# A change to a kernel

A Trainium2 kernel in raw Bass. Each change is traced through the code before it is run; then its result is given, and at the end why.

## The inputs

From the reference program:

~~~python
D_MODEL = 2048
BATCH = 1
SEQ = 256
DEPTH = 2
CHUNK = 64
EPS = 1e-6
M_HEADS = 8
M_DV = D_MODEL // 2 // M_HEADS
M_DK = M_DV // 2
M_CONV = 4
G_HEADS = 4
G_DV = D_MODEL // 2 // G_HEADS
G_DK = G_DV // 2
G_RANK = 16
G_TAU = 16.0
S5_GROUP = 16
S5_GROUPS = D_MODEL // S5_GROUP
S5_STATE = 64
D_FF = ((8 * D_MODEL) // 3 + 127) // 128 * 128
FFN_CONV = 3
M_QK = M_HEADS * M_DK
M_V = M_HEADS * M_DV
G_QK = G_HEADS * G_DK
G_V = G_HEADS * G_DV
SPLITS = (M_QK, M_QK, M_V, M_V, M_HEADS, M_HEADS, G_QK, G_QK, G_V, G_V, G_RANK)
SPLIT_IDX = tuple(np.cumsum(SPLITS)[:-1].tolist())
IN_WIDTH = sum(SPLITS)
MIX_WIDTH = M_V + G_V
N_EVEN = (DEPTH + 1) // 2
N_ODD = DEPTH // 2
kernel_name = "hybrid_mlstm_gla_s5_streaming_encoder"
~~~

The reference program's inputs, by name, type and shape:

~~~text
x: float32 [1, 256, 2048]
norm_mix: float32 [2, 2048]
norm_ffn: float32 [2, 2048]
ffn_w_up: float32 [2, 2048, 11008]
ffn_conv_w: float32 [2, 3, 11008]
ffn_conv_b: float32 [2, 11008]
ffn_w_down: float32 [2, 5504, 2048]
norm_final: float32 [2048]
w_in: float32 [1, 2048, 6176]
m_conv_w: float32 [1, 4, 1024]
m_conv_b: float32 [1, 1024]
m_b_igate: float32 [1, 8]
m_b_fgate: float32 [1, 8]
m_head_norm: float32 [1, 1024]
g_w_gate: float32 [1, 16, 512]
g_b_gate: float32 [1, 512]
g_head_norm: float32 [1, 1024]
w_out: float32 [1, 2048, 2048]
s5_lambda_re: float32 [1, 128, 64]
s5_lambda_im: float32 [1, 128, 64]
s5_log_dt: float32 [1, 128]
s5_b_re: float32 [1, 128, 64, 16]
s5_b_im: float32 [1, 128, 64, 16]
s5_c_re: float32 [1, 128, 16, 64]
s5_c_im: float32 [1, 128, 16, 64]
s5_d: float32 [1, 2048]
s5_w_glu: float32 [1, 2048, 2048]
s5_b_glu: float32 [1, 2048]
~~~

## The kernel

This version passes the check below. Parts that the changes do not touch are left out, as marked.

~~~python
import math
from contextlib import ExitStack, contextmanager
import concourse.bass as bass
from concourse import mybir
P = 128
D = 2048
L = 256
KT = D // P
FF = ((8 * D) // 3 + P - 1) // P * P
FT = FF // P
EPS = 1e-6
# ... lines 12 to 17 stand in the diff
T5 = 4
C5 = L // T5
SLOTS = 4
Y_PARTS = [(0, 4), (4, 8), (8, 12), (12, 14), (14, 16)]
BT = 8
BW = BT * P
RING = 4
LEAD = 2
DOWN_BLOCKS = [8, 7, 7, 7, 7, 7]
ROT_FREE = 19
IN_TILES = 49
B_IN, B_OUT = 0, 2 * IN_TILES
B_UP0 = B_OUT + 2 * KT
# ... lines 31 to 36 left out
Q_OUT = IN_TILES - KT
Q_UP0 = Q_OUT + KT
Q_DN0 = Q_UP0 + 2 * FT
Q_GLU = Q_DN0 + KT
Q_UP1 = Q_GLU + KT
Q_DN1 = Q_UP1 + 2 * FT
N_UP0 = Q_OUT - 1
N_GLU = N_UP0 + 2 * FT
N_UP1 = N_GLU + KT
COLS = {}
_at = 0
for _name, _n in (("g_mix0", KT), ("g_ffn0", KT), ("g_mix1", KT), ("g_ffn1", KT), ("g_final", KT),
# ... lines 49 to 55 stand in the diff
class Chain:
    def __init__(self, eng, sem):
        self.eng, self.sem, self.n, self.off = eng, sem, 0, 0
# ... lines 59 to 63 left out
    def loop(self, start, end, per):
        n0 = self.n
        with self.eng.Fori(start, end) as i:
            self.off = per * (i - start)
            yield i
            assert self.n - n0 == per, f"{self.n - n0} steps in the body"
        self.n, self.off = n0 + per * (end - start), 0
def hybrid_encoder(nc, t, out):
    f32, f32r, i32, u32 = mybir.dt.float32, mybir.dt.float32r, mybir.dt.int32, mybir.dt.uint32
    ACT, ALU = mybir.ActivationFunctionType, mybir.AluOpType
    V, A, G, TE = nc.vector, nc.scalar, nc.gpsimd, nc.tensor
    MUL, ADD, SUB, MAX, MIN = ALU.mult, ALU.add, ALU.subtract, ALU.max, ALU.min
    ctx = ExitStack()
    with ctx:
        def sem(name):
            return ctx.enter_context(nc.semaphore(name))
# ... lines 80 to 88 left out
        hi = sb("hi", [P, RING, BW], f32r)
        lo = sb("lo", [P, RING, BW], f32r)
# ... lines 91 to 100 left out
        xx = sb("xx", [P, KT, 2, L], f32r)
        xh, xl = xx[:, :, 0, :], xx[:, :, 1, :]
        par = sb("par", [P, NCOLS])
        ident = sb("ident", [P, P])
        ones = sb("ones", [P, P])
        strip = sb("strip", [P, 2 * HEADS - 1])
        ssq = sb("ssq", [P, L])
        sqt = sb("sqt", [P, L])
        rstd = sb("rstd", [P, L])
        sqt_root = sb("sqt_root", [P, L])
        ut = sb("ut", [P, 2, 4, L])
# ... lines 112 to 114 left out
        tab = sb("tab", [P, 3, 2 * L])
# ... lines 116 to 125 left out
        with ExitStack() as phase:
            gqk = ph("gqk", [P, 2 * G_HEADS, L])
            mqk = ph("mqk", [P, 8, L])
            vals = ph("vals", [P, 2, KT * P])
            gates = ph("gates", [P, KT, L])
            nt = ph("nt", [P, KT, L])
            decay = ph("decay", [P, G_HEADS, L])
            xk = ph("xk", [P, 2, G_HEADS, L])
            at = ph("at", [P, G_HEADS, 3, P])
# ... lines 135 to 152 left out
        psum = [ctx.enter_context(nc.psum_tensor(f"bank{i}", [P, 512], f32)) for i in range(8)]
        acc = psum[0:2]
        pb = psum[2:8]
        def col(name, j=0, n=P):
            return par[0:n, COLS[name] + j:COLS[name] + j + 1]
        ones_l = ones[:, 0:1].broadcast_to([P, L])
        sq = cgv[:, :, :].rearrange("p a b -> p (a b)")
        flat = ut[:, :, :, :].rearrange("p a b t -> p (a b t)")
        rows = flat[0:M_HEADS, 2 * L:].rearrange("p (a t) -> p a t", t=L)
        xe = flat[:, 0:6 * P].rearrange("p (s m t) -> p s m t", s=2, m=3)
        st = flat[:, 6 * P:12 * P].rearrange("p (s m t) -> p s m t", s=2, m=3)
        pt_t = ut[:, 0, 0:2, :].rearrange("p a b -> p (a b)")
        bd = th[:, :, :].rearrange("p a b -> p (a b)").rearrange("p (s m d c) -> p s m d c", s=2, m=4, d=2)
# ... lines 166 to 172 stand in the diff
        fin = uu[:, :, :, :, :].rearrange("p q m k c -> p (q m k c)").rearrange("p (k t) -> p k t", k=KT)
        ych = uu
        turned_back = [x.rearrange("p a b -> p (a b)").rearrange("p (a z m c) -> p a z m c", a=2, z=2, m=4)
                       for x in (ut[:, 0, :, :], tab[:, 1:3, :])]
        xo = ut[:, 1, :, :].rearrange("p a b -> p (a b)").rearrange("p (s z m c) -> p s z m c", s=2, z=2, m=4)
        by_cos = (cgv[:, :, :].rearrange("p a (m c) -> p a m c", m=4),
                  tab[:, 0, :].rearrange("p (a m c) -> p a m c", a=2, m=4))
        by_sin = [acc[o][:, :].rearrange("p (a m c) -> p a m c", a=2, m=4) for o in range(2)]
        rdat = lowt[:, :, :].rearrange("p s (m c) -> p s m c", m=4)
        states = pb[2:5]
        rr5 = rstd[:, 0:C5]
        def tiles(x, k0, k1):
            return x[:, k0:k1, :].rearrange("p k (j c) -> p j k c", j=T5)
        z5 = nt[:, 2:8, :].rearrange("p a b -> p (a b)").rearrange("p (n m) -> p n m", m=PAIRS)
# ... lines 187 to 195 left out
        hi_done, lo_done, block_used = sem("hi_done"), sem("lo_done"), sem("block_used")
        tile_read = sem("tile_read")
        low_done, conv_new = sem("low_done"), sem("conv_new")
        gate_new, glu_new = sem("gate_new"), sem("glu_new")
# ... lines 200 to 215 left out
        rows_new, em_new, a_turned, a_t_new = sem("rows_new"), sem("em_new"), sem("a_turned"), sem("a_t_new")
        v_staged, v_copied = sem("v_staged"), sem("v_copied")
        gla_x, gla_e, gla_qk = sem("gla_x"), sem("gla_e"), sem("gla_qk")
        gla_mm, gla_copied = sem("gla_mm"), sem("gla_copied")
        nm_bc, xe_new, e_new, e_masked = sem("nm_bc"), sem("xe_new"), sem("e_new"), sem("e_masked")
        s_done, st_new, num_done, num_read = sem("s_done"), sem("st_new"), sem("num_done"), sem("num_read")
# ... lines 222 to 227 stand in the diff
        x_zero = sem("x_zero")
        x_done, x_read, in_new = sem("x_done"), sem("x_read"), sem("in_new")
        r_new, q_new, xo_new = sem("r_new"), sem("q_new"), sem("xo_new")
# ... lines 231 to 233 left out
        def place(b0, n, j):
            return (b0 + j) % RING, (b0 + j) // RING + 1, n // RING
        def act_split(a, b0, n, i, js):
            for j in js:
                s, first, per = place(b0, n, j)
                a.wait_ge(raw_full[s], 16 * first + 16 * per * i)
                if b0 + j >= RING or not isinstance(i, int):
                    a.wait_ge(block_used, b0 + j - RING + 1 + n * i)
                A.activation(hi[:, s, :], raw[:, s, :], ACT.Copy).then_inc(hi_done, 1)
        def dve_split(v, b0, n, i, js):
            for j in js:
                s, _, _ = place(b0, n, j)
                v.wait_ge(hi_done, b0 + j + 1 + n * i)
                V.tensor_tensor(lo[:, s, :], raw[:, s, :], hi[:, s, :].bitcast(f32),
                                SUB).then_inc(lo_done, 1)
        def pe_tile(p, b0, n, i, j0, q, q_i, blocks, x2, ready):
            bank = acc[q % 2]
            if q >= 2:
                p.wait_ge(tile_read, q - 1 + q_i)
            k, total = 0, sum(blocks)
            for m, nk in enumerate(blocks):
                s, _, _ = place(b0, n, j0 + m)
                p.wait_ge(lo_done, b0 + j0 + m + 1 + n * i)
                ready(k + nk)
                for x in range(nk):
                    w = slice(x * P, x * P + P)
                    if k == 0:
                        TE.matmul(bank[:, :], hi[:, s, w], x2[:, k, :, :], start=True, stop=False)
                        last = TE.matmul(bank[:, L:], lo[:, s, w], x2[:, k, 0, :], start=False, stop=False)
                    else:
                        TE.matmul(bank[:, L:], lo[:, s, w], x2[:, k, 0, :], start=False, stop=False)
                        last = TE.matmul(bank[:, :], hi[:, s, w], x2[:, k, :, :], start=False,
                                         stop=k == total - 1)
                    k += 1
                last.then_inc(block_used, 1)
        def low_half(a, q, used, **kw):
            a.wait_ge(block_used, used)
            A.activation(lowt[:, q % 2, :], acc[q % 2][:, L:], ACT.Copy, **kw).then_inc(low_done, 1)
# ... lines 272 to 274 left out
        def pool_squares(g, chain, n, q0, new=tile_read):
# ... lines 276 to 283 left out
            G.tensor_tensor(ssq[:, :], ssq[:, :], sqt[:, :], ADD).then_inc(ssq_ready, 1)
            g.wait_ge(ssq_ready, n - 1)
        def pe_norm(p, n):
            p.wait_ge(ssq_ready, n - 1)
            TE.matmul(pb[5][:, 0:L], ones[:, :], ssq[:, :], start=True, stop=True).then_inc(norm_sum, 1)
        def act_norm(a, n):
            a.wait_ge(norm_sum, n)
            A.activation(sqt_root[:, :], pb[5][:, 0:L], ACT.Sqrt, bias=col("eps"),
                         scale=1.0 / D).then_inc(norm_root, 1)
# ... lines 293 to 295 left out
        def dve_scaled(v, n, gain):
            for q in range(4):
# ... lines 298 to 302 left out
                last.then_inc(u_new, 1)
# ... lines 304 to 306 left out
        def dve_low(v, n, q):
            v.wait_ge(xh_new, 4 * (n - 1) + q + 1)
            V.tensor_tensor(xl[:, 4 * q:4 * q + 4, :], ut[:, q % 2, :, :],
                            xh[:, 4 * q:4 * q + 4, :].bitcast(f32), SUB).then_inc(xl_new, 1)
        def act_high(a, n):
            for q in range(4):
                a.wait_ge(u_new, 4 * (n - 1) + q + 1)
                A.activation(xh[:, 4 * q:4 * q + 4, :], ut[:, q % 2, :, :], ACT.Copy).then_inc(xh_new, 1)
        block = ctx.enter_context(nc.Block())
        @block.sync
        def _(sp):
# ... lines 318 to 320 left out
            sp.dma_start(par[:, :], t["par"]).then_inc(params_in, 16)
            sp.dma_start(wg, t["g_w_gate"]).then_inc(gate_in, 16)
            def fetch(b0, n, i, j, src, width):
                s, _, _ = place(b0, n, j)
                if b0 + j >= RING or not isinstance(i, int):
                    sp.wait_ge(lo_done, b0 + j - RING + 1 + n * i)
# ... lines 327 to 442 left out
        def _(g):
# ... lines 444 to 535 left out
            for m in range(8):
# ... lines 537 to 543 left out
                G.tensor_tensor(v[:, :, 1, :], b[:, :, 1, :], mid, SUB).then_inc(gla_x, 1)
# ... lines 545 to 550 left out
            def turns(n, m0, m1):
# ... lines 552 to 554 left out
                gr, gi = (rho[:, 0, part, pr].unsqueeze(2).broadcast_to([P, m1 - m0, n]) for part in range(2))
# ... lines 556 to 560 left out
                G.tensor_tensor(rot_c[:, pr, n:2 * n], w[:, 0], w[:, 1], SUB)
                return G.tensor_tensor(rot_s[:, pr, n:2 * n], w[:, 2], w[:, 3], ADD)
            def next_unit():
                gr, gi = rho[:, 0, 0, :], rho[:, 0, 1, :]
                G.tensor_tensor(rtmp[:, 0, :], gr, gr, MUL)
                G.tensor_tensor(rtmp[:, 1, :], gi, gi, MUL)
# ... lines 567 to 573 stand in the diff
                G.tensor_scalar(x[:, :, 1], rho[:, 1, part, :], 1.0, None, MUL)
                ins = G.tensor_scalar(rho[:, 0, part, :], rho[:, 1, part, :], 1.0, None, MUL)
            chain(ins)
# ... lines 577 to 579 left out
            for i in range(KT):
                g.wait_ge(tile_read, Q_OUT + 1 + i)
                chain(G.tensor_tensor(sqt[:, :], h[:, i, :], h[:, i, :], MUL))
                if i == 0:
                    chain(G.tensor_scalar(ssq[:, :], sqt[:, :], 1.0, None, MUL))
                else:
                    ins = G.tensor_tensor(ssq[:, :], ssq[:, :], sqt[:, :], ADD)
# ... lines 587 to 600 left out
            g.wait_ge(block_used, B_DN0)
# ... lines 602 to 636 left out
            def tile_squares(kt):
                g.wait_ge(tile_read, Q_DN0 + 1 + kt)
# ... lines 639 to 670 left out
        def _(a):
            chain = Chain(a, act_chain)
            for q in range(4):
# ... lines 674 to 676 left out
                A.activation(ut[:, q % 2, :, :], h[:, 4 * q:4 * q + 4, :], ACT.Square).then_inc(sq_new, 1)
# ... lines 678 to 686 left out
            A.activation(rows[:, 2, :], rows[:, 2, :], ACT.Ln, bias=col("one", n=M_HEADS)).then_inc(ln_done, 1)
            with a.Fori(0, 4) as i:
                for m in range(2):
                    act_split(a, B_IN + 4, 4, i, range(2 * m, 2 * m + 2))
                    low_half(a, 1 + m, B_IN + 4 + 2 * m + 4 * i,
                             scale=par[:, bass.ds(COLS["gqk_scale"] + 2 * i + m, 1)])
            def tanh_of_conv(i, m):
                a.wait_ge(conv_new, 1 + m + 2 * i)
                A.activation(th[:, m, :], cg[:, :], ACT.Tanh, scale=0.5).then_inc(tanh_done, 1)
            def conv_tile(i, m):
                act_split(a, B_IN + 20, 4, i, range(2 * m, 2 * m + 2))
# ... lines 698 to 701 left out
                low_half(a, 9 + m, B_IN + 20 + 2 * m + 4 * i)
            conv_tile(0, 0)
            conv_tile(0, 1)
            with a.Fori(1, 4) as i:
                conv_tile(i, 0)
# ... lines 707 to 713 stand in the diff
                A.activation(xk[:, i % 2, :, :], xk[:, i % 2, :, :], ACT.Exp,
                             scale=1.0 / G_TAU).then_inc(gla_e, 1)
                act_split(a, B_IN + 36, 4, i, range(2, 4))
                if i % 2 == 1:
                    g = i // 2
                    a.wait_ge(block_used, B_IN + 34 + V_BLOCKS * (g + 1))
                    A.activation(vals[:, 1, 4 * P * g:4 * P * (g + 1)], (pb[5] if g % 2 == 0 else acc[1])[:, :],
# ... lines 721 to 740 stand in the diff
                    A.activation(xe[:, m % 2, :, :], xe[:, m % 2, :, :], ACT.Exp).then_inc(e_new, 1)
                low_half(a, 17 + k, b)
                if k >= 2:
                    a.wait_ge(gate_new, k - 1)
# ... lines 745 to 758 stand in the diff
                act_high(a, 2 + layer)
                def high(i):
                    a.wait_ge(a_new, layer * FT + i + 1)
                    A.activation(ah[:, bass.ds(i, 1), :], th[:, 1:2, :], ACT.Copy).then_inc(ah_new, 1)
                def up_pair(i, first):
                    act_split(a, b_up + LEAD, 4, i, range(0, 2))
# ... lines 765 to 767 left out
                    act_split(a, b_up + LEAD, 4, i, range(2, 4))
                    a.wait_ge(conv_new, 8 + 2 * layer * FT + 1 + 2 * i)
                    A.activation(th[:, 0, :], cg[:, :], ACT.Tanh, scale=0.5).then_inc(tanh_done, 1)
# ... lines 771 to 788 left out
                if layer == 0:
# ... lines 790 to 797 left out
                    A.activation(sqt_root[:, 0:C5], pb[5][:, 0:C5], ACT.Sqrt, bias=col("eps"),
                                 scale=1.0 / D).then_inc(norm_root, 1)
# ... lines 800 to 810 left out
            def gained(i, s):
                kt = 2 * i + s
                a.wait_ge(tile_read, Q_DN0 + 1 + kt)
                A.activation(us[:, :, bass.ds(kt, 1), :].squeeze(2),
                             h[:, bass.ds(kt, 1), :].squeeze(1).rearrange("p (c j) -> p j c", j=T5), ACT.Copy,
                             scale=par[:, bass.ds(COLS["g_mix1"] + kt, 1)]).then_inc(us_new, 1)
# ... lines 817 to 866 left out
            def steps_of(kt):
                if kt >= 2:
                    a.wait_ge(q_new, kt - 1)
                A.activation(rdat[:, kt % 2, :, 1:], r_step[:, 4 * kt:4 * kt + 4].unsqueeze(2).broadcast_to(
                    [P, 4, C5 - 1]), ACT.Copy).then_inc(r_new, 1)
# ... lines 872 to 915 left out
        def _(v):
# ... lines 917 to 940 left out
            v.wait_ge(block_used, 2)
            V.tensor_scalar(rows[:, 0, :], acc[0][0:8, 0:L], col("b_i", n=8), None, ADD)
            V.tensor_scalar(rows[:, 1, :], acc[0][32:40, 0:L], col("b_f", n=8), None, ADD)
            V.tensor_scalar(glr, acc[0][64:80, 0:L], 1.0, None, MUL).then_inc(tile_read, 1)
# ... lines 945 to 950 left out
            V.scalar_tensor_tensor(rows[:, 2, :], rows[:, 1, :], -1.0, rows[:, 1, :], MUL, MIN).then_inc(neg2_new, 1)
            with v.Fori(0, 4) as i:
                for m in range(2):
                    dve_split(v, B_IN + 4, 4, i, range(2 * m, 2 * m + 2))
                    v.wait_ge(low_done, 1 + m + 2 * i)
                    V.scalar_tensor_tensor(gqk[:, 2 * i + m, :], acc[(1 + m) % 2][:, 0:L],
                                           par[:, bass.ds(COLS["gqk_scale"] + 2 * i + m, 1)],
                                           lowt[:, (1 + m) % 2, :], MUL, ADD).then_inc(tile_read, 1)
# ... lines 959 to 969 left out
            V.tensor_tensor(rows[:, 4, :], rows[:, 2, :], rows[:, 5, :], ADD).then_inc(rows_new, 1)
            def conv(q, low, used, o, base, taps):
                joined(v, q, low).then_inc(tile_read, 1)
                v.wait_ge(tile_read, used)
# ... lines 974 to 1000 left out
            def value_half(g):
                v.wait_ge(block_used, B_IN + 34 + V_BLOCKS * (g + 1))
# ... lines 1003 to 1042 left out
            def exponents(m):
                s = m % 2
                v.wait_ge(nm_bc, m + 1)
                V.tensor_scalar(xe[:, s, 0:2, :].rearrange("p a t -> p (a t)"), pb[s][:, 0:L],
                                a_t[:, 0, m:m + 1], 0.0, ADD, MIN)
                V.tensor_scalar(xe[:, s, 2, :], pb[s][:, P:L], a_t[:, 1, m:m + 1], 0.0, ADD,
                                MIN).then_inc(xe_new, 1)
            def weights(m):
                s = m % 2
                v.wait_ge(e_masked, m + 1)
                v.wait_ge(s_done, m + 1)
                if m >= 2:
                    v.wait_ge(num_done, m - 1)
# ... lines 1056 to 1061 stand in the diff
                    gla_copy(6 + k)
                if 0 <= k - 3 < M_HEADS:
# ... lines 1064 to 1106 stand in the diff
            def ffn(b_up, b_dn, q_up, q_dn, n, layer, gain):
                dve_norm(v, chain, n)
                dve_scaled(v, 2 + layer, gain)
# ... lines 1110 to 1114 left out
                def low(i):
                    v.wait_ge(ah_new, layer * FT + 1 + i)
                    V.tensor_tensor(al[:, bass.ds(i, 1), :], th[:, 1:2, :],
                                    ah[:, bass.ds(i, 1), :].bitcast(f32), SUB).then_inc(al_new, 1)
                def up_pair(i, first):
                    dve_split(v, b_up + LEAD, 4, i, range(0, 2))
# ... lines 1121 to 1147 left out
            def output_products(i, s, part):
                kt = 2 * i + s
                cr, ci = bc_in[:, s, 1, :, 0, :], bc_in[:, s, 1, :, 1, :]
                for d, (x, y) in enumerate(((cr, 2 * part), (ci, 1 - part))):
                    last = V.tensor_tensor(
                        pq_cp[:, d], x.unsqueeze(3).broadcast_to([P, 4, S5_P, T5]),
                        powers[:, bass.ds(4 * kt, 4), 0:T5, y].unsqueeze(2).broadcast_to([P, 4, S5_P, T5]), MUL)
                last.then_inc(s5_cq_new, 1)
# ... lines 1156 to 1179 left out
            v.wait_ge(block_used, B_GLU)
# ... lines 1181 to 1200 left out
            def turned(kt):
# ... lines 1202 to 1204 left out
                V.tensor_tensor(by_sin[o][:, 0], by_cos[o][:, 1], by_sin[o][:, 0], SUB).then_inc(in_new, 1)
# ... lines 1206 to 1216 left out
            def gelu_low(x):
                k0, k1 = Y_PARTS[x]
                v.wait_ge(glh_new, x + 1)
                V.tensor_tensor(tiles(xl, k0, k1), ych[:, k0 // 4, :, k0 % 4:k0 % 4 + k1 - k0, :],
                                tiles(xh, k0, k1).bitcast(f32), SUB).then_inc(gll_new, 1)
            def gated(i, m):
                joined(v, Q_GLU + m, N_GLU + 1 + m + 4 * i).then_inc(tile_read, 1)
# ... lines 1224 to 1263 left out
        def _(p):
            p.wait_ge(consts_ready, 1)
            for q in range(4):
# ... lines 1267 to 1270 left out
                last.then_inc(sq_used if q < 3 else norm_sum, 1)
# ... lines 1272 to 1275 left out
            for j in range(2):
                p.wait_ge(lo_done, j + 1)
# ... lines 1278 to 1283 left out
                last.then_inc(block_used, 1)
            p.wait_ge(gate_in, 16)
            p.wait_ge(tile_read, 1)
# ... lines 1287 to 1289 left out
            last.then_inc(z_done, 1)
            def pairs_of_tiles(b0, q0, n, x2, ready, start=0):
                with p.Fori(start, n) as i:
                    for m in range(2):
                        pe_tile(p, b0, 4, i, 2 * m, q0 + m, 2 * i, two, x2, ready)
            pairs_of_tiles(B_IN + 2, 1, 8, xx, always)
            def value_blocks(g, js):
                banks = pb[4:6] if g % 2 == 0 else acc
                if js[0] == 0:
                    if g == 1:
                        p.wait_ge(tile_read, 17)
# ... lines 1301 to 1303 left out
                for j in js:
                    b = B_IN + 34 + V_BLOCKS * g + j
                    s, _, _ = place(b, 4, 0)
                    p.wait_ge(lo_done, b + 1)
                    for x in range(2):
                        k, w = 2 * j + x, slice(x * 4 * P, (x + 1) * 4 * P)
                        for half in range(2):
# ... lines 1311 to 1313 left out
                            last = TE.matmul(banks[half][:, :], xl[:, k, r], hi[:, s, w], start=False,
                                             stop=k == KT - 1)
                    last.then_inc(block_used, 1)
            p.wait_ge(rows_new, 1)
            for half in range(2):
                last = TE.transpose(pb[3][:, half * M_HEADS:(half + 1) * M_HEADS],
                                    rows[:, 3, half * P:(half + 1) * P], ident[0:M_HEADS, 0:M_HEADS])
            last.then_inc(a_turned, 1)
            def gla_level(m):
# ... lines 1323 to 1329 left out
                for x in range(G_HEADS):
                    if m == 0:
                        last = TE.matmul(pb[0][:, x * P:(x + 1) * P], xk[:, 0, x, 0:P], xk[:, 0, x, P:L],
                                         start=True, stop=True)
                        continue
                    for c in range(2):
                        w = slice(c * P, (c + 1) * P)
                        lhs, rhs = (xk[:, s, x, w], xk[:, s, x, w]) if m < 8 else (gqk[:, 4 + x, w], gqk[:, x, w])
                        last = TE.matmul(pb[2 * s + x // 2][:, (x % 2 * 2 + c) * P:(x % 2 * 2 + c + 1) * P],
                                         lhs, rhs, start=True, stop=True)
                last.then_inc(gla_mm, 1)
# ... lines 1341 to 1345 left out
            def scores(m):
                s = m % 2
                r = slice(M_DK * (m % 2), M_DK * (m % 2) + M_DK)
# ... lines 1349 to 1352 left out
                TE.matmul(pb[s][:, 0:L], ident[0:HEADS, m:m + 1].broadcast_to([HEADS, P]), neg_m,
                          start=True, stop=True).then_inc(nm_bc, 1)
                TE.matmul(pb[2 + s][:, 0:L], mqk[r, 4 + m // 2, 0:P], mqk[r, m // 2, :], start=True, stop=True)
                TE.matmul(pb[2 + s][:, L:L + P], mqk[r, 4 + m // 2, P:L], mqk[r, m // 2, P:L],
                          start=True, stop=True).then_inc(s_done, 1)
            def select(m):
# ... lines 1359 to 1368 stand in the diff
                if m == 0:
                    p.wait_ge(v_staged, V_GROUPS)
                else:
                    squares(m - 1)
                vs = slice(m * P, (m + 1) * P)
                s0, s1 = st[:, s, 0:2, :].rearrange("p a t -> p (a t)"), st[:, s, 2, :]
                TE.matmul(pb[5][0:HEADS, 0:L], select(m), s0, start=m == 0, stop=m == M_HEADS - 1,
                          skip_group_check=True)
                TE.matmul(pb[5][0:HEADS, P:L], select(m), s1, start=False, stop=m == M_HEADS - 1,
                          skip_group_check=True)
                TE.matmul(pb[4][:, 0:L], vals[:, 0, vs], s0, start=True, stop=True)
# ... lines 1380 to 1395 stand in the diff
                    gla_level(7 + k)
                if 0 <= k - 2 < M_HEADS:
# ... lines 1398 to 1414 stand in the diff
                def down(i, m):
                    pe_tile(p, b_dn, 12, i, 6 * m, q_dn + m, 2 * i, DOWN_BLOCKS, aa,
                            lambda k: p.wait_ge(al_new, layer * FT + k))
                if layer == 1:
                    with p.Fori(0, KT // 2) as i:
# ... lines 1420 to 1425 left out
                with p.Fori(1, KT // 2) as i:
# ... lines 1427 to 1430 left out
            def kt_turn(i, s, wait):
# ... lines 1432 to 1443 left out
                for m in range(4):
                    last = TE.transpose(pb[0][:, m * P:(m + 1) * P], pt[:, s, m, :, :].rearrange("p a n -> p (a n)"),
                                        ident[:, :])
                last.then_inc(s5_kt_turned, 1)
            ffn(B_UP0, B_DN0, Q_UP0, Q_DN0, 2, 0)
            p.wait_ge(ssq_ready, 2)
            for j in range(T5):
                last = TE.matmul(pb[5][:, 0:C5], steps[:, j, :, :, :].rearrange("p w q r -> p (w q r)"),
                                 ssq[:, :].rearrange("p (c j) -> p j c", j=T5)[:, j], start=j == 0, stop=j == T5 - 1)
            last.then_inc(norm_sum, 1)
            def chunk_states(kt):
# ... lines 1455 to 1459 left out
                for part in range(2):
                    for m in range(4):
                        for r in halves:
                            last = TE.matmul(states[(kt + 1) % 3][r, part * L + m * C5:part * L + (m + 1) * C5],
                                             p_op[r, s, 4 * part + m, :], uu[r, kt // 4, m, kt % 4, :],
                                             start=True, stop=True)
                last.then_inc(x_done, 1)
            def chunk_outputs(kt):
                s, o, bank = kt % SLOTS, kt % 2, pb[kt // 2 % 2]
# ... lines 1469 to 1478 left out
                for m in range(4):
                    for part in range(2):
                        for r in halves:
                            last = TE.matmul(bank[r, cols[m]], c_op[r, s, 4 * part + m, :], xo[r, o, part, m, :],
                                             start=False, stop=part == 1, skip_group_check=True)
                last.then_inc(y_done, 1)
# ... lines 1485 to 1492 left out
            def glu_part(m, k0, k1):
                bank = acc[(Q_GLU + m) % 2]
                for k in range(k0, k1):
                    s, _, _ = place(B_GLU, 4, 2 * m + k // BT)
                    w = slice(k % BT * P, k % BT * P + P)
                    if k % BT == 0:
                        p.wait_ge(lo_done, B_GLU + 2 * m + k // BT + 1)
# ... lines 1500 to 1502 left out
                    if k == 0:
                        TE.matmul(bank[:, :], hi[:, s, w], xx[:, k, :, :], start=True, stop=False)
                        last = TE.matmul(bank[:, L:], lo[:, s, w], xx[:, k, 0, :], start=False, stop=False)
                    else:
                        TE.matmul(bank[:, L:], lo[:, s, w], xx[:, k, 0, :], start=False, stop=False)
                        last = TE.matmul(bank[:, :], hi[:, s, w], xx[:, k, :, :], start=False, stop=k == KT - 1)
                return last
            p.wait_ge(q_new, KT)
            glu_part(0, 0, 8).then_inc(block_used, 1)
# ... lines 1512 to 1514 left out
            glu_part(0, 12, KT).then_inc(block_used, 1)
            glu_part(1, 12, KT).then_inc(block_used, 2)
# ... lines 1517 to 1527 left out
def lay_out(inp):
# ... lines 1529 to 1534 left out
    at = np.cumsum([0, 512, 512, 1024, 1024, 8, 8, 512, 512, 1024, 1024, 16])
# ... lines 1536 to 1549 left out
    par = np.zeros((P, NCOLS), z)
    def put(name, x):
        x = x.reshape(x.shape[0], -1)
        par[0:x.shape[0], COLS[name]:COLS[name] + x.shape[1]] = x
    for name, x in (("g_mix0", f["norm_mix"][0]), ("g_mix1", f["norm_mix"][1]), ("g_ffn0", f["norm_ffn"][0]),
                    ("g_ffn1", f["norm_ffn"][1]), ("g_final", f["norm_final"]), ("b_g", f["g_b_gate"][0]),
                    ("g_mhead", f["m_head_norm"][0]), ("g_ghead", f["g_head_norm"][0]), ("s5_d", f["s5_d"][0]),
# ... lines 1557 to 1561 left out
    taps = np.concatenate([f["m_conv_w"][0], f["m_conv_b"][0][None]])
    put("mconv", taps.reshape(5, 8, P).transpose(2, 1, 0))
    put("b_i", f["m_b_igate"][0][:, None])
# ... lines 1565 to 1572 stand in the diff
    def states(x):
        return np.ascontiguousarray(x.reshape(PAIRS, 2 * S5_N, *x.shape[2:]).swapaxes(0, 1))
    dt = np.repeat(f["s5_log_dt"][0][:, None], S5_N, 1)
# ... lines 1576 to 1595 left out
~~~

## The check

Each version is built for the chip and then run in the instruction-level simulator with its race detector on. The run must end, and the outputs must be finite and agree with the reference within bounds. A version can fail by a data race, a semaphore race, a deadlock, NaN or inf, wrong values, a read of memory that it has not written, or a refusal by the build. The simulator fills memory that was never written with NaN and refuses most reads of bytes that still belong to an earlier tile.

## Change 1, to the kernel above

~~~diff
--- before.py
+++ after.py
@@ -12,6 +12,8 @@
 M_HEADS, M_DV, M_DK = 8, 128, 64
 G_HEADS, G_DV, G_DK, G_RANK, G_TAU = 4, 256, 128, 16, 16.0
 HEADS = M_HEADS + G_HEADS
+G_ROW = 32
+ROWS = G_ROW + HEADS
 S5_P, S5_N = 16, 64
 S5_G = D // S5_P
 PAIRS = S5_G // 2
@@ -49,7 +51,7 @@
                   ("up0", FT * 8), ("up1", FT * 8), ("mconv", 8 * 5), ("b_i", 1), ("b_f", 1),
                   ("b_g", G_HEADS), ("g_mhead", M_HEADS), ("g_ghead", 2 * G_HEADS), ("s5_d", KT),
                   ("b_glu", KT), ("gqk_scale", 2 * G_HEADS),
-                  ("inv_dv", 1), ("one", 1), ("eps", 1)):
+                  ("inv_dv", 1), ("eps_row", 1), ("one", 1), ("eps", 1)):
     COLS[_name] = _at
     _at += _n
 NCOLS = _at
@@ -166,7 +168,7 @@
         bb = lowt[:, 0, :].rearrange("p (x m c) -> p x m c", x=4, m=4)
         pq_pt = sumt[:, :, :].rearrange("p a (m c r) -> p a m c r", m=4, r=T5)
         pq_cp = cgv[:, :, :].rearrange("p a (m c r) -> p a m c r", m=4, r=T5)
-        dd, rss, rr = rstd[0:HEADS, :], sqt_root[0:HEADS, :], ssq[0:HEADS, :]
+        dd, rss, rr = rstd[0:M_HEADS, :], sqt_root[0:ROWS, :], ssq[0:ROWS, :]
         glr = cv[0:G_RANK, :]
         wg = nt[0:G_RANK, 0:2, :].rearrange("p a b -> p (a b)")
         neg_m, exp_m = sqt[0:HEADS, :], ssq[0:M_HEADS, :]
@@ -222,6 +224,7 @@
         rows_done, dd_new, root_rows = sem("rows_done"), sem("dd_new"), sem("root_rows")
         rr_new, rr_bc = sem("rr_new"), sem("rr_bc")
         mix_new, mixh_new, mixl_new = sem("mix_new"), sem("mixh_new"), sem("mixl_new")
+        dd_square, gated_new = sem("dd_square"), sem("gated_new")
         us_new, u_out, uk_new = sem("us_new"), sem("u_out"), sem("uk_new")
         u_in = [sem(f"u_in{x}") for x in range(KT // 2)]
         p_full, c_full, t_full, rot_full = ([sem(f"{x}_full{s}") for s in range(SLOTS)] for x in ("p", "c", "t", "rot"))
@@ -567,7 +570,7 @@
                 chain(G.tensor_tensor(rho[:, 1, 1, :], gr, gi, MUL))
                 G.tensor_tensor(gr, rtmp[:, 0, :], rtmp[:, 1, :], SUB)
                 chain(G.tensor_scalar(gi, rho[:, 1, 1, :], 2.0, None, MUL))
-            g.wait_ge(mix_new, KT)
+            g.wait_ge(mixl_new, 4)
             G.memset(rot_c[:, :, 0], 1.0)
             G.memset(rot_s[:, :, 0], 0.0)
             for part, x in enumerate((rot_c, rot_s)):
@@ -707,7 +710,7 @@
                 conv_tile(i, 1)
             tanh_of_conv(3, 1)
             a.wait_ge(rows_new, 1)
-            A.activation(exp_m, rows[:, 4, :], ACT.Exp, scale=-1.0).then_inc(em_new, 1)
+            A.activation(exp_m, rows[:, 4, :], ACT.Exp, scale=-2.0).then_inc(em_new, 1)
             for i in range(8):
                 act_split(a, B_IN + 36, 4, i, range(2))
                 a.wait_ge(gla_x, i + 1)
@@ -721,20 +724,33 @@
                                  ACT.Copy).then_inc(v_copied, 1)
             def numerators(m):
                 a.wait_ge(num_done, m + 1)
-                if m >= 1:
-                    a.wait_ge(rows_done, m)
                 if m < M_HEADS:
+                    if m >= 1:
+                        a.wait_ge(rows_done, m)
                     A.activation(nt[:, m, :], pb[4][:, 0:L], ACT.Copy)
                     A.activation(sq[:, 0:L], pb[4][:, 0:L], ACT.Square).then_inc(num_read, 1)
                 else:
-                    x = 2 * m - M_HEADS
-                    A.activation(nt[:, x:x + 2, :], pb[4][:, :].rearrange("p (a b) -> p a b", a=2), ACT.Copy)
-                    A.activation(sq, pb[4][:, :], ACT.Square).then_inc(num_read, 1)
+                    x, bank = 2 * m - M_HEADS, pb[4 - m % 2]
+                    if m >= M_HEADS + 2:
+                        a.wait_ge(rows_done, m - 1)
+                    A.activation(nt[:, x:x + 2, :], bank[:, :].rearrange("p (a b) -> p a b", a=2), ACT.Copy)
+                    A.activation(tab[:, m % 2, :], bank[:, :], ACT.Square).then_inc(num_read, 1)
             for k in range(16):
                 b = B_IN + 68 + 2 * k
                 act_split(a, b, 4, 0, range(2))
-                if 0 <= k - 5:
+                if 0 <= k - 5 < M_HEADS:
                     numerators(k - 5)
+                if k == 13:
+                    a.wait_ge(rows_done, M_HEADS)
+                    A.activation(dd, pb[5][0:M_HEADS, 0:L], ACT.Square).then_inc(dd_square, 1)
+                    numerators(M_HEADS)
+                    numerators(M_HEADS + 1)
+                if k >= 14:
+                    numerators(M_HEADS + k - 12)
+                if k == 15:
+                    a.wait_ge(dd_new, 1)
+                    A.activation(rss, rss, ACT.Sqrt, bias=col("eps_row", n=ROWS),
+                                 scale=col("inv_dv", n=ROWS)).then_inc(root_rows, 1)
                 m = k - 3
                 if 0 <= m < M_HEADS:
                     a.wait_ge(xe_new, m + 1)
@@ -745,14 +761,17 @@
                 a.wait_ge(tile_read, 18 + k)
                 A.activation(th[:, k % 2, :], sumt[:, (17 + k) % 2, :], ACT.Tanh,
                              scale=0.5).then_inc(tanh_done, 1)
-            numerators(HEADS - 1)
-            a.wait_ge(dd_new, 1)
-            A.activation(rss, rss, ACT.Sqrt, bias=col("eps", n=HEADS),
-                         scale=col("inv_dv", n=HEADS)).then_inc(root_rows, 1)
-            for k in range(KT):
-                a.wait_ge(mix_new, k + 1)
-                A.activation(xh[:, k, :], ut[:, 0, k % 4, :], ACT.Copy).then_inc(mixh_new, 1)
-            with a.Fori(0, KT // 2) as i:
+            def mix_high(q):
+                a.wait_ge(mix_new, 2 * q + 2)
+                A.activation(xh[:, 4 * q:4 * q + 4, :], nt[:, 4 * q:4 * q + 4, :], ACT.Copy).then_inc(mixh_new, 1)
+            a.wait_ge(block_used, B_OUT)
+            mix_high(0)
+            mix_high(1)
+            act_split(a, B_OUT + LEAD, 4, 0, range(1))
+            mix_high(2)
+            mix_high(3)
+            act_split(a, B_OUT + LEAD, 4, 0, range(1, 4))
+            with a.Fori(1, KT // 2) as i:
                 act_split(a, B_OUT + LEAD, 4, i, range(4))
             def ffn(b_up, b_dn, q_up, n, layer):
                 act_norm(a, n)
@@ -1056,6 +1075,25 @@
                 V.scalar_tensor_tensor(st[:, s, :, :].rearrange("p a t -> p (a t)"), pb[2 + s][:, 0:384],
                                        M_DK ** -0.5 / 4, xe[:, s, :, :].rearrange("p a t -> p (a t)"),
                                        MUL, MUL).then_inc(st_new, 1)
+            def gated_head(k):
+                m = k if k < M_HEADS else M_HEADS + (k - M_HEADS) // 2
+                gain = col("g_mhead", k) if k < M_HEADS else col("g_ghead", k - M_HEADS)
+                v.wait_ge(num_read, m + 1)
+                v.wait_ge(gate_new, k + 1)
+                V.scalar_tensor_tensor(nt[:, k, :], nt[:, k, :], gain, gates[:, k, :], MUL, MUL).then_inc(gated_new, 1)
+            def mixed(x):
+                v.wait_ge(rr_bc, x + 1)
+                v.wait_ge(gated_new, 2 * x + 2)
+                if x < 4:
+                    r = pb[(0, 1, 3, 4)[x]][:, :].rearrange("p (a t) -> p a t", a=2)
+                else:
+                    r = pb[5 if x < 6 else 2][:, x % 2 * L:x % 2 * L + L].unsqueeze(1).broadcast_to([P, 2, L])
+                V.scalar_tensor_tensor(nt[:, 2 * x:2 * x + 2, :], nt[:, 2 * x:2 * x + 2, :], 0.5, r,
+                                       MUL, MUL).then_inc(mix_new, 1)
+            def mix_low(q):
+                v.wait_ge(mixh_new, q + 1)
+                V.tensor_tensor(xl[:, 4 * q:4 * q + 4, :], nt[:, 4 * q:4 * q + 4, :],
+                                xh[:, 4 * q:4 * q + 4, :].bitcast(f32), SUB).then_inc(mixl_new, 1)
             for k in range(16):
                 dve_split(v, B_IN + 68 + 2 * k, 4, 0, range(2))
                 if k < 3:
@@ -1064,43 +1102,56 @@
                     exponents(k - 3)
                 if 0 <= k - 4 < M_HEADS:
                     weights(k - 4)
+                if 0 <= k - 6 < M_HEADS:
+                    gated_head(k - 6)
+                if k == 12:
+                    chain(V.memset(rss, 1.0))
+                if k == 13:
+                    v.wait_ge(dd_square, 1)
+                    v.wait_ge(em_new, 1)
+                    chain(V.scalar_tensor_tensor(dd, exp_m, 1e30, dd, MIN, MAX))
+                    chain(V.scalar_tensor_tensor(rss[0:M_HEADS, :], dd, EPS * M_DV, pb[5][0:M_HEADS, L:], MUL, ADD))
+                if k >= 14:
+                    for x in range(2 * k - 20, 2 * k - 16) if k == 14 else range(12, 14):
+                        gated_head(x)
+                if k == 15:
+                    v.wait_ge(rows_done, HEADS)
+                    V.tensor_scalar(rss[G_ROW:ROWS, :], pb[2][G_ROW:ROWS, 0:L], 1.0, None, MUL).then_inc(dd_new, 1)
+                    v.wait_ge(root_rows, 1)
+                    V.reciprocal(rr, rss).then_inc(rr_new, 1)
                 joined(v, 17 + k, 17 + k).then_inc(tile_read, 1)
+                if k == 15:
+                    mixed(0)
+                    mixed(1)
+                    mixed(2)
                 v.wait_ge(tanh_done, 8 + 1 + k)
                 if k < M_HEADS:
                     V.tensor_scalar(gates[:, k, :], th[:, k % 2, :], 1.0, None, ADD).then_inc(gate_new, 1)
                 else:
                     V.scalar_tensor_tensor(gates[:, k, :], th[:, k % 2, :], 1.0, sumt[:, (17 + k) % 2, :],
                                            ADD, MUL).then_inc(gate_new, 1)
-            chain(V.memset(dd, 1.0))
-            v.wait_ge(rows_done, HEADS)
-            v.wait_ge(em_new, 1)
-            chain(V.tensor_scalar(dd[0:M_HEADS, :], pb[5][0:M_HEADS, 0:L], 1.0, None, MUL))
-            chain(V.scalar_tensor_tensor(dd[0:M_HEADS, :], dd[0:M_HEADS, :], -1.0, dd[0:M_HEADS, :], MUL, MAX))
-            chain(V.tensor_tensor(dd[0:M_HEADS, :], dd[0:M_HEADS, :], exp_m, MAX))
-            chain(V.reciprocal(dd, dd))
-            chain(V.tensor_tensor(rss, pb[5][0:HEADS, L:], dd, MUL))
-            V.tensor_tensor(rss, rss, dd, MUL).then_inc(dd_new, 1)
-            v.wait_ge(root_rows, 1)
-            chain(V.reciprocal(rss, rss))
-            V.tensor_tensor(rr, rss, dd, MUL).then_inc(rr_new, 1)
-            def mix_low(k):
-                v.wait_ge(mixh_new, k + 1)
-                V.tensor_tensor(xl[:, k, :], ut[:, 0, k % 4, :], xh[:, k, :].bitcast(f32), SUB).then_inc(mixl_new, 1)
-            for k in range(KT):
-                v.wait_ge(rr_bc, k + 1)
-                gain = col("g_mhead", k) if k < M_HEADS else col("g_ghead", k - M_HEADS)
-                chain(V.scalar_tensor_tensor(ut[:, 1, k % 4, :], nt[:, k, :], gain, pb[k % 2][:, 0:L], MUL, MUL))
-                V.scalar_tensor_tensor(ut[:, 0, k % 4, :], ut[:, 1, k % 4, :], 0.5, gates[:, k, :],
-                                       MUL, MUL).then_inc(mix_new, 1)
-                if k >= 1:
-                    mix_low(k - 1)
-            mix_low(KT - 1)
+            gated_head(14)
+            gated_head(15)
+            mix_low(0)
+            mixed(3)
+            mixed(4)
+            mix_low(1)
+            mixed(5)
+            dve_split(v, B_OUT + LEAD, 4, 0, range(1))
+            mixed(6)
+            mixed(7)
+            mix_low(2)
+            mix_low(3)
+            dve_split(v, B_OUT + LEAD, 4, 0, range(1, 2))
             def residual_tile(i, m, q0, used):
                 v.wait_ge(block_used, used)
                 chain(V.tensor_tensor(h[:, 2 * i + m, :], acc[(q0 + m) % 2][:, 0:L], h[:, 2 * i + m, :], ADD))
                 V.tensor_tensor(h[:, 2 * i + m, :], acc[(q0 + m) % 2][:, L:], h[:, 2 * i + m, :],
                                 ADD).then_inc(tile_read, 1)
-            with chain.loop(0, KT // 2, 2) as i:
+            residual_tile(0, 0, Q_OUT, B_OUT + 2)
+            dve_split(v, B_OUT + LEAD, 4, 0, range(2, 4))
+            residual_tile(0, 1, Q_OUT, B_OUT + 4)
+            with chain.loop(1, KT // 2, 2) as i:
                 for m in range(2):
                     dve_split(v, B_OUT + LEAD, 4, i, range(2 * m, 2 * m + 2))
                     residual_tile(i, m, Q_OUT, B_OUT + 2 * m + 2 + 4 * i)
@@ -1359,10 +1410,15 @@
                 return strip[:, HEADS - 1 - m:2 * HEADS - 1 - m]
             def squares(m):
                 p.wait_ge(num_read, m + 1)
-                for e in range(1 if m < M_HEADS else 2):
-                    last = TE.matmul(pb[5][0:HEADS, L:], select(m), sq[:, e * L:(e + 1) * L], start=False,
-                                     stop=m == HEADS - 1 and e == 1, skip_group_check=True)
-                last.then_inc(rows_done, 1)
+                if m < M_HEADS:
+                    TE.matmul(pb[5][0:HEADS, L:], select(m), sq[:, 0:L], start=False,
+                              stop=m == M_HEADS - 1, skip_group_check=True).then_inc(rows_done, 1)
+                else:
+                    for e in range(2):
+                        last = TE.matmul(pb[2][G_ROW:ROWS, 0:L], select(m - M_HEADS), tab[:, m % 2, e * L:(e + 1) * L],
+                                         start=m == M_HEADS and e == 0, stop=m == HEADS - 1 and e == 1,
+                                         skip_group_check=True)
+                    last.then_inc(rows_done, 1)
             def mlstm_head(m):
                 s = m % 2
                 p.wait_ge(st_new, m + 1)
@@ -1380,16 +1436,17 @@
                 TE.matmul(pb[4][:, P:L], vals[:, 1, vs], s1, start=False, stop=True,
                           skip_group_check=True).then_inc(num_done, 1)
             def gla_head(m):
-                squares(M_HEADS + m - 1)
+                bank = pb[4 - m % 2]
                 for e in range(2):
                     vs = slice((M_HEADS + 2 * m + e) * P, (M_HEADS + 2 * m + e + 1) * P)
-                    TE.matmul(pb[4][:, e * L:(e + 1) * L], vals[:, 0, vs],
+                    TE.matmul(bank[:, e * L:(e + 1) * L], vals[:, 0, vs],
                               at[:, m, 0:2, :].rearrange("p a t -> p (a t)"), start=True, stop=True)
-                    last = TE.matmul(pb[4][:, e * L + P:(e + 1) * L], vals[:, 1, vs], at[:, m, 2, :],
+                    last = TE.matmul(bank[:, e * L + P:(e + 1) * L], vals[:, 1, vs], at[:, m, 2, :],
                                      start=False, stop=True, skip_group_check=True)
                 last.then_inc(num_done, 1)
             for k in range(16):
-                pe_tile(p, B_IN + 66 + 2 * k, 4, 0, 0, 17 + k, 0, two, xx, always)
+                pe_tile(p, B_IN + 66 + 2 * k, 4, 0, 0, 17 + k, 0, two, xx,
+                        (lambda n: squares(HEADS - 1) if n == KT else None) if k == 15 else always)
                 if k == 0:
                     p.wait_ge(v_staged, V_GROUPS)
                 if k < 2:
@@ -1398,17 +1455,51 @@
                     scores(k - 2)
                 if 0 <= k - 4 < M_HEADS:
                     mlstm_head(k - 4)
-                if k >= 12:
-                    gla_head(k - 12)
-            squares(HEADS - 1)
+                if k == 12:
+                    squares(M_HEADS - 1)
+                    gla_head(0)
+                    gla_head(1)
+                if k == 13:
+                    squares(M_HEADS)
+                    squares(M_HEADS + 1)
+                    gla_head(2)
+                if k == 14:
+                    squares(M_HEADS + 2)
+                    gla_head(3)
             p.wait_ge(rr_new, 1)
-            for k in range(KT):
-                m = k if k < M_HEADS else M_HEADS + (k - M_HEADS) // 2
-                if k >= 2:
-                    p.wait_ge(mix_new, k - 1)
-                TE.matmul(pb[k % 2][:, 0:L], ident[0:HEADS, m:m + 1].broadcast_to([HEADS, P]), rr,
-                          start=True, stop=True).then_inc(rr_bc, 1)
-            pairs_of_tiles(B_OUT, Q_OUT, KT // 2, xx, lambda k: p.wait_ge(mixl_new, k))
+            for x in range(4):
+                bank = pb[(0, 1, 3, 4)[x]]
+                for e in range(2):
+                    m = 2 * x + e
+                    last = TE.matmul(bank[:, e * L:(e + 1) * L], ident[0:M_HEADS, m:m + 1].broadcast_to([M_HEADS, P]),
+                                     rr[0:M_HEADS, :], start=True, stop=True)
+                last.then_inc(rr_bc, 1)
+            for m in range(G_HEADS):
+                TE.matmul(pb[5 if m < 2 else 2][:, m % 2 * L:m % 2 * L + L],
+                          ident[G_ROW:ROWS, G_ROW + m:G_ROW + m + 1].broadcast_to([HEADS, P]),
+                          rr[G_ROW:ROWS, :], start=True, stop=True).then_inc(rr_bc, 1)
+            def out_part(m, j):
+                q, s = Q_OUT + m, place(B_OUT, 4, 2 * m + j)[0]
+                bank = acc[q % 2]
+                if j == 0:
+                    p.wait_ge(tile_read, q - 1)
+                p.wait_ge(lo_done, B_OUT + 2 * m + j + 1)
+                for x in range(BT):
+                    k, w = BT * j + x, slice(x * P, x * P + P)
+                    if k % 4 == 0:
+                        p.wait_ge(mixl_new, k // 4 + 1)
+                    if k == 0:
+                        TE.matmul(bank[:, :], hi[:, s, w], xx[:, k, :, :], start=True, stop=False)
+                        last = TE.matmul(bank[:, L:], lo[:, s, w], xx[:, k, 0, :], start=False, stop=False)
+                    else:
+                        TE.matmul(bank[:, L:], lo[:, s, w], xx[:, k, 0, :], start=False, stop=False)
+                        last = TE.matmul(bank[:, :], hi[:, s, w], xx[:, k, :, :], start=False, stop=k == KT - 1)
+                return last
+            out_part(0, 0).then_inc(block_used, 1)
+            out_part(1, 0)
+            out_part(0, 1).then_inc(block_used, 1)
+            out_part(1, 1).then_inc(block_used, 2)
+            pairs_of_tiles(B_OUT, Q_OUT, KT // 2, xx, always, start=1)
             def ffn(b_up, b_dn, q_up, q_dn, n, layer):
                 pe_norm(p, n)
                 pairs_of_tiles(b_up, q_up, FT, xx, u_ready(2 + layer))
@@ -1565,8 +1656,10 @@
     put("b_f", f["m_b_fgate"][0][:, None])
     par[:, COLS["gqk_scale"]:COLS["gqk_scale"] + G_HEADS] = G_DK ** -0.5
     par[:, COLS["gqk_scale"] + G_HEADS:COLS["gqk_scale"] + 2 * G_HEADS] = 1.0
+    par[:, COLS["inv_dv"]] = 1.0
     par[0:M_HEADS, COLS["inv_dv"]] = 1.0 / M_DV
-    par[M_HEADS:HEADS, COLS["inv_dv"]] = 1.0 / G_DV
+    par[G_ROW:ROWS, COLS["inv_dv"]] = 1.0 / G_DV
+    par[G_ROW:ROWS, COLS["eps_row"]] = EPS
     par[:, COLS["one"]] = 1.0
     par[:, COLS["eps"]] = EPS
     arrays["par"] = par
~~~

### Trace

1. The diff, in order.
   - Constants: `G_ROW = 32`, `ROWS = 44`. New `par` column `eps_row`.
   - Views: `dd = rstd[0:8]`, `rss = sqt_root[0:44]`, `rr = ssq[0:44]`.
   - Semaphores: `dd_square` and `gated_new` are new.
   - GpSimd: the wait `mix_new, KT` becomes `mixl_new, 4`.
   - ScalarE: `exp_m` uses scale -2. GLA numerators alternate `pb[4]`/`pb[3]`, with squares in `tab[:, m % 2]`. The root moves into k=15. `mix_high(q)` takes four tiles, and the first out-projection splits are unrolled.
   - VectorE: `gated_head`, `mixed` and `mix_low(q)`. The denominator chain moves to k=12, 13 and 15. The first two residual tiles are unrolled.
   - TensorE: GLA squares go to `pb[2][32:44, 0:L]`. The broadcasts use `pb[0], pb[1], pb[3], pb[4], pb[5], pb[2]`. `out_part` handles blocks 98..101.
   - `lay_out`: `inv_dv` is 1 elsewhere, and `eps_row` is EPS on rows 32..43.

2. Is the algebra the same? The old result is 1/(dd·sqrt(S/(dv·dd²)+EPS)) = 1/sqrt(S/dv + EPS·dd²). The new mLSTM row is `dd*EPS*M_DV + S`, with dd already squared, times 1/128, `eps_row` 0. That is the same. A GLA row is S/256 + EPS, with no dd. The factors gain, gates, 0.5 and r are all present. A large finite exp(-2m) is capped by MIN 1e30, and 1e30·1.28e-4 is finite.

3. Rows with no head. Rows 8..31 hold 1.0 from `V.memset(rss, 1.0)`; scale 1 and bias 0 give root 1. Rows 36..43 receive sums through `select(m - 8)`. If `strip` is one-hot as the old selection needs, they are 0, the root is 1e-3 and the reciprocal 1000, and `ident` multiplies them by 0. All 44 rows are written before the Sqrt. `par` starts as zeros, so `eps_row` exists on every row.

4. Legality at partition 32. The squares output `pb[2][32:44]` and the operands `ident[32:44]`, `rr[32:44]` start at 32, a position the Trainium skill's TensorE page allows. `mixed` has one PSUM input. `V.tensor_scalar(rss[32:44], pb[2][32:44])` is a plain copy. No GpSimd instruction in the diff touches PSUM.

5. PSUM banks for GLA. `gla_head(0)` writes `pb[4]` after `squares(7)`, which waits `num_read >= 8`. `gla_head(1)` writes `pb[3]`. Its last VectorE read was `weights(7)`, and `st_new 8` was awaited in `mlstm_head(7)` at k=11. `gla_head(2)` follows `squares(8)` (`num_read` 9); `gla_head(3)` follows `squares(9)` (`num_read` 10). `pb[2]` was last read by `weights(6)`, before `st_new 7`. The flag `start` is set once, at m=8 and e=0, clearing quadrant 1 only. The later seven matmuls accumulate on the same columns.

6. `tab` slots: m=8 slot 0, m=9 slot 1, m=10 slot 0 after `rows_done >= 9`, m=11 slot 1 after `rows_done >= 10`. Both follow the square that read the slot. Other users of `tab` at this time would be in left-out lines; the printed ones are in the S5 layer.

7. Deadlock at k=12 and 13? TensorE k=12: tile, then `squares(7)`, needing ScalarE `numerators(7)` at k=12, met by `num_done 8`. ScalarE k=13 splits 94 and 95 (`block_used` 91, 92), waits `rows_done 8`, squares dd, then runs `numerators(8)` and `(9)` on `num_done` 9 and 10, both from TensorE k=12. Its `low_half` needs `block_used 94`, from TensorE tile k=13, whose `lo_done` 94 came from VectorE k=12. VectorE k=13 waits `dd_square`, which does not depend on that iteration's `joined`. No cycle.

8. k=14 and 15. TensorE k=14 runs `squares(10)` on `num_read 11`, from ScalarE k=14 and `num_done 11` of k=13. ScalarE k=15 splits 98 and 99 (`block_used` 95, 96), then `numerators(11)` on `num_done 12`. TensorE k=15 reaches `ready(16)` after `lo_done 98`, produced by VectorE k=14, and does `squares(11)`. `rows_done` is then 12 = HEADS. VectorE copies rows and raises `dd_new`, ScalarE raises `root_rows`, VectorE raises `rr_new`. ScalarE's `low_half` comes after the root and VectorE's `joined` after `rr_new`, so neither precedes what it needs. `squares(11)` sits between accumulating matmuls of another bank.

9. `pb[5]`: ScalarE reads 0:L after `rows_done 8`; VectorE reads L: after `dd_square`. TensorE writes it again only after `rr_new`. `exp_m` and `rr` share `ssq`, but the exp_m read is chained at k=13. GpSimd rewrites `ssq` only after `tile_read 34`, which follows `block_used 100` and hence the broadcasts.

10. `gated_head`: x=0..7 at k=6..13, x=8..11 at k=14 (`num_read` 9, 10; `gate_new` up to 12), x=12, 13 at k=15 (`num_read 11`, `gate_new 14`), and 14, 15 after the loop (`num_read 12`, `gate_new 16`). `mixed(x)` waits `gated_new >= 2x+2`, covering the same-engine read after write, which the VectorE page says DRAIN does not cover.

11. Broadcast counts: x=0..3 give `rr_bc` 1..4, m=0..3 give 5..8. `mixed(4)` waits 5 and reads `pb[5][:, 0:L]`; the m=1 matmul writes `pb[5][:, L:]` and raises 6. Does anything order these? `mix_low(0)` before it waits `mixh_new 1`, which rests on `block_used 98` and `mix_new 2`, both possible before that matmul. So no semaphore orders them; `mixed(6)` and m=3 in `pb[2]` likewise. The bytes are disjoint, but the PSUM page makes simultaneous access to one bank and quadrant a collision.

12. How near in time? TensorE issues twelve 256-column matmuls with no wait between them, m=1 being the tenth. VectorE passes `joined`, three 512-element `mixed`, a gate, two gated heads, a 1024-element `mix_low(0)` that waits for a ScalarE copy, and `mixed(3)` before `mixed(4)`. At about one element per cycle this is over 4 µs after the first broadcasts. The matmul is likely finished, though fp32 matmul cost is not stated in the Trainium skill. The access is byte-clean but its bank safety rests on time.

13. `xh`/`xl` overwrite: ScalarE waits `block_used, B_OUT` before `mix_high(0)`, so all in-projection reads of `xx` are over. `mix_low` follows `mixh_new`. For `mix_high(1)`, `mix_new 4` needs `mixed(3)`, which needs only `mix_low(0)`. `mix_high(2)` needs 6, reached by `mixed(5)`, ahead of VectorE's split of block 100, whose `hi` ScalarE made before `mix_high(2)`. `mix_high(3)` needs 8, from `mixed(7)`. No cycle.

14. `out_part`: blocks 98, 100, 99, 101. After them `block_used` is 99, 99, 100, 102. Block 102 reuses slot 2 at count 99, block 103 slot 3 at 100 (99 read), block 104 slot 0 at 101 (100 read). `lo_done` waits are 99, 101, 100, 102; VectorE splits 101 before its first residual. Residual waits are 100 and 102, on `acc[1]` then `acc[0]`. `tile_read` waits are 32 and 33, then 34 at i=1. TensorE's loop starting at 1 expects block 102: 98+0+1+4 = 103. `chain.loop(1, 8, 2)` still makes two steps.

15. The mix counters now end at 8, 4 and 4. The only printed outside wait was changed to `mixl_new, 4`. Any other would be in left-out lines.

16. Every semaphore count closes, the values agree, and new operands are legal. The riskiest access is `mixed(4)` reading half of `pb[5]` while the other half's writer is unordered. It closes on disjoint columns plus the VectorE work before it, `mix_low(0)` with its `v.wait_ge(mixh_new, q + 1)`, not on a semaphore. The forecast is a pass, with a PSUM bank conflict as the chief alternative.

Verdict before the run: it passes the check (chance of passing: 73 in 100).

### Result

The version failed with a data race.

~~~text
PsumBankConflict: PSUM bank conflict (core 0): DVE READ(bank7) and the earlier PE WRITE(bank7) both use PSUM bank 7, partitions 0-31, and nothing orders them: the earlier instruction is PE instruction #1644 and engine DVE is only synchronized with PE instructions through #1643.
Prior Instruction I-6980 :  PE Matmult out=[dt.float32@bank7_set+256:[[512, 128], [1, 256]]] in=[dt.float32@ssq_set+8192:[[256, 12], [1, 256]], dt.float32@ident_set+4129:[[128, 12], [0, 128]]] start_tensor_calc=True stop_tensor_calc=True tile_size=(32, 128) tile_position=(32, 0)  update:S[rr_bc]++1
Current Instruction I-4347 : DVE TensorScalarPtr wait:S[gated_new]>=10 out=[dt.float32@nt_set+2048:[[4096, 128], [1, 512]]] in=[dt.float32@nt_set+2048:[[4096, 128], [1, 512]], 0.5, dt.float32@bank7_set:[[512, 128], [0, 2], [1, 256]]] op0=AluOpType.mult reverse0=False op1=AluOpType.mult reverse1=False apply_transpose=False is_tensor_scalar_addr=False is_scalar_tensor_tensor=True is_tensor_tensor_scan=False negate_second_output=False  update:S[mix_new]++1
~~~

## Trying a fix

Step 11 found it: `mixed(4)` (`gated_new` 10) reads `bank7`, which is `pb[5]`, after `rr_bc` 5, while PE #1644 writes `bank7` at +256. The repair tried here awaits both matmuls of a shared bank: 6 here, and 8 for `mixed(6)` in `pb[2]`.

~~~diff
--- before.py
+++ after.py
@@ -1083,5 +1083,5 @@
                 V.scalar_tensor_tensor(nt[:, k, :], nt[:, k, :], gain, gates[:, k, :], MUL, MUL).then_inc(gated_new, 1)
             def mixed(x):
-                v.wait_ge(rr_bc, x + 1)
+                v.wait_ge(rr_bc, x + 1 if x < 4 else x // 2 * 2 + 2)
                 v.wait_ge(gated_new, 2 * x + 2)
                 if x < 4:
~~~

The waits become 1, 2, 3, 4, 6, 6, 8, 8, so every read of a broadcast bank follows its last writer. TensorE issues all eight increments after `rr_new` with no further wait, so no cycle arises and no count changes. The remaining risk is a fault further on that this one hid, in `out_part`, in the unrolled residual tiles or in a left-out user of the same tensors; the printed counts there agree. Chance of passing: 87 in 100.

The patched version passed the check.

The run confirms that the build, the race detector and the values pass with waits for 6 and 8; the patched version was not run on a chip. The patch cures the fault in `pb[5]` and likewise in `pb[2]`, where no run tested the wait for 8 alone. It gives up only the chance for `mixed(4)` and `mixed(6)` to start before the bank's other half is written.

## Why change 1 failed

The rule that decides the case, from the message and the PSUM page, is that two engines on one bank and quadrant need ordering even at disjoint columns.

Before the change each broadcast had its bank to itself: `pb[k % 2][:, 0:L]` was written once per `k`, the reader waited for `rr_bc` at `k + 1`, and TensorE waited for `mix_new` at `k - 1` before it wrote that bank again. A wait for the reader's own broadcast was then enough.

On a chip the hazard is real: the PSUM page reports `PSUM_COLLISION` for a TensorE write against a VectorE read at disjoint columns. Whether the two would ever coincide after the intervening VectorE work is not run.

The trace in hindsight. Step 11 found the pair, the count of 5 against 6 and the page's rule, and correctly said that "no semaphore orders them". Step 12 then went wrong by weighing elapsed time: "The matmul is likely finished". Step 16 counted that estimate as closing the access, through disjoint columns and `v.wait_ge(mixh_new, q + 1)`, and left the bank conflict as the chief alternative. The stated check has a race detector, and the message objects that "nothing orders them", whatever time has passed.

The wait in `mix_low(0)` was shown in step 11 itself to rest on `block_used` 98 and `mix_new` 2, both possible before the `m = 1` matmul, so it could not serve as the closing line. The first statement of step 16, that every semaphore count closes, is false for the waits on 5 and 7; the patched version waits for 6 and 8 there. The recounted block and slot numbers of steps 7 and 14 hold.

To carry over. When one engine reads part of a PSUM bank that another engine fills in several writes, check that the reader is ordered against every write into that bank and quadrant: it waits for the write, or the write waits for it. An estimate of elapsed time orders nothing.
